# Two hybrid mixing layers with expert lookup, then two retention-style layers

A Trainium2 kernel in raw Bass, and a series of changes to it. Each change is traced through the code, then its result is given.

One `Core` object holds all SBUF buffers and one PSUM tensor `ps` of eight banks, and `build` runs `modulation`, two `first_layer` calls, `second_setup` and two `second_layer` calls. Each engine has a done counter: `op` raises it by one unless `quiet` is set, `now` gives a ticket for the current count, and `wait` turns tickets into semaphore waits; DMAs raise their own counters by 16. Hardware loops come from `seq.loop`, where a named ticket with `back=1` stands for the same instruction one trip earlier; `make` builds twice so that the second build knows these counts. In `peer`, TensorE computes query groups into banks 5 to 7, ScalarE copies them to `qT`, `route` picks experts on VectorE, GpSimd gathers their rows, and `ahead` does work for the next layer beside it.

## The inputs

The reference program's inputs, by name, type and shape:

~~~text
x: float32 [1, 256, 1024]
c: float32 [1, 1024]
ctx: float32 [1, 256, 1024]
c_ctx: float32 [1024]
norm1_g: float32 [2, 1024]
norm2_g: float32 [2, 1024]
w_mod: float32 [2, 1024, 6144]
b_mod: float32 [2, 6144]
w_in: float32 [2, 1024, 10240]
q_norm_g: float32 [2, 64]
k_norm_g: float32 [2, 64]
lam_vecs: float32 [2, 4, 64]
attn_norm_g: float32 [2, 128]
pool_w: float32 [2, 4, 256, 256]
pool_scale: float32 [2, 1024]
conv_w: float32 [2, 3, 1024]
conv_out_w: float32 [2, 1024, 1024]
w_out: float32 [2, 1024, 1024]
peer_wq: float32 [2, 1024, 2048]
peer_keys: float32 [2, 8, 2, 128, 128]
peer_u: float32 [2, 16384, 1024]
peer_v: float32 [2, 16384, 1024]
p_2: float32 [2, 1, 256, 256]
norm_g_2: float32 [2, 1024]
w_in_2: float32 [2, 1024, 4096]
ret_norm_g_2: float32 [2, 512]
q_norm_g_2: float32 [2, 128]
k_norm_g_2: float32 [2, 128]
rel_bias_2: float32 [32, 4]
w_out_2: float32 [2, 1024, 1024]
w_ple_2: float32 [2, 256, 1024]
ple_norm_g_2: float32 [2, 1024]
w_ple_gate_2: float32 [2, 1024, 1024]
~~~

## The kernel

This version passes the check below. Parts that the changes do not touch are left out, as marked.

~~~python
import math
from contextlib import ExitStack, contextmanager
import numpy as np
import concourse.bass as bass
from concourse import mybir
F32 = mybir.dt.float32
U32 = mybir.dt.uint32
ALU = mybir.AluOpType
ACT = mybir.ActivationFunctionType
AX_X = mybir.AxisListType.X
P = 128
BANK = 512
D = 1024
KC = D // P
SEQ = 256
NT = 2
N_HEADS, HEAD_DIM = 8, 64
GRID_W = 64
EPS = 1e-6
POOL_SIZES = (2, 4, 8, 16)
POOL_G = 256
K_OFF, V_OFF, POOL_OFF, CIN_OFF, GATE_OFF = 1024, 2048, 3072, 4096, 7168
N_EXPERTS, N_KEYS = 16384, 128
PEER_HEADS, TOPK = 8, 16
RET_HEADS = 4
NEG_INF = -1e30
N_BUCKETS, MAX_DISTANCE = 32, 2048
class Counter:
    def __init__(self, sem, step):
        self.sem, self.step, self.count = sem, step, 0
class Ticket:
    def __init__(self, counter, count, loops):
        self.counter, self.count, self.loops = counter, count, loops
class Loop:
    def __init__(self, name, n):
        self.name, self.n, self.reg, self.per, self.start = name, n, None, {}, {}
class Schedule:
# ... lines 38 to 40 left out
    def counter(self, name, step=1):
        c = Counter(self.ctx.enter_context(self.nc.semaphore(name)), step)
        self.counters[name] = c
        return c
    def ticket(self, counter):
        return Ticket(counter, counter.count, tuple(self.loops))
    def name(self, name, ticket):
        self.found["named"][name] = (ticket.count, [l.name for l in ticket.loops])
        return ticket
    def named(self, name, counter):
        count, loops = self.known["named"].get(name, (1, []))
        return Ticket(counter, count, tuple(l for l in self.loops if l.name in loops))
# ... lines 53 to 65 left out
    def loop(self, name, n):
        l = Loop(name, n)
        per = self.known["per"].get(name, {})
        l.per = {c: per.get(k, 0) for k, c in self.counters.items()}
        l.start = {c: c.count for c in self.counters.values()}
        with self.nc.Fori(0, n) as reg:
            l.reg = reg
            self.loops.append(l)
            yield reg
            self.loops.pop()
        self.found["per"][name] = {k: c.count - l.start[c] for k, c in self.counters.items()}
        for c in self.counters.values():
            c.count = l.start[c] + (c.count - l.start[c]) * n
# ... lines 79 to 83 left out
    def now(self):
        return self.seq.ticket(self.done)
    def wait(self, *tickets, back=0):
        for t in tickets:
            if t is not None:
                v = self.seq.value(t, back)
                if not isinstance(v, int) or v > 0:
                    self.engine.wait_ge(t.counter.sem, v)
    def op(self, method, *args, after=(), free=False, name=None, quiet=False, plain=False, **kw):
        self.wait(*after)
        if not free:
            self.wait(self.now())
        if plain:
            self.settle()
        ins = method(*args, **kw)
        if quiet:
            return None
        self.done.count += 1
        ins.then_inc(self.done.sem, 1)
        t = self.now()
        if name:
            self.seq.name(name, t)
        return t
    def settle(self):
        self.engine.sem_inc(self.settled, 1)
    def dma(self, out, in_, counter, after=()):
        self.wait(*after)
        self.engine.dma_start(out, in_).then_inc(counter.sem, 16)
        counter.count += 16
        return self.seq.ticket(counter)
class Core:
    def __init__(self, nc, ctx, known, dram):
# ... lines 116 to 138 left out
        def sb(name, *shape, dt=F32):
            return ctx.enter_context(nc.sbuf_tensor(name, [P, *shape], dt))
# ... lines 141 to 154 left out
        self.ps = ctx.enter_context(nc.psum_tensor("ps", [P, 8, BANK], F32))
        self.w_free = [None, None]
        self.bank_free = [[] for _ in range(8)]
    def ba(self, tile):
        return self.big[:, tile, 3 * D:4 * D]
    def all_now(self):
        return [e.now() for e in (self.pe, self.dve, self.act, self.pool)]
    def load_row(self, i, row, after, parts=P):
        n = row.shape[-1]
        return self.sp.dma(self.bc[0:parts, i, 0:n], row.broadcast_to((parts, n)), self.bc_landed[i], after)
    def load_weights(self, slot, src, view, after):
        for s, v in zip(src, view):
            t = self.sp.dma(v, s, self.w_landed[slot], after)
        return t
    def linear(self, name, lhs, lhs_ready, tiles, chunks, source, evacuate, kc=KC, rows=P,
# ... lines 170 to 175 left out
        for b in used:
            self.pe.wait(*self.bank_free[b])
        turns = chunks // 2
        def body(turn):
            for s in range(2):
                self.sp.wait(w_free[s])
                if turns > 1:
                    self.sp.wait(self.seq.named(f"{name}.read{s}", self.pe.done), back=1)
                chunk = (turn, s) if by_slot else (turn * 2 + s,)
                landed = self.load_weights(s, [source(*chunk)], [view[s]], ())
                self.pe.wait(landed)
                for i, tile in enumerate(tiles):
                    b = s * nb + i
                    if turns > 1:
                        self.pe.wait(self.seq.named(f"{name}.out{b}", self.evac_by.done), back=1)
                    for k in range(kc):
                        last = self.pe.op(self.nc.tensor.matmul, self.ps[0:rows, b, :], lhs(k, tile),
# ... lines 193 to 204 left out
    def transposed(self, src, src_ready, n_tiles, dst, kc=KC):
        i = 0
        for tile in range(n_tiles):
            for k0 in range(0, kc, 4):
                b = i % 8
                self.pe.wait(*src_ready, *self.bank_free[b])
                for j in range(4):
                    last = self.pe.op(self.nc.tensor.transpose, self.ps[:, b, j * P:(j + 1) * P],
                                      src(tile)[:, (k0 + j) * P:(k0 + j + 1) * P], self.ident[:, :],
                                      free=True, quiet=j < 3)
                t = self.act.op(self.nc.scalar.copy, dst[:, k0:k0 + 4, tile * P:(tile + 1) * P],
                                self.ps[:, b, :].rearrange("p (k t) -> p k t", k=4),
                                after=[last], free=True)
                self.bank_free[b] = [t]
                i += 1
        return t
# ... lines 221 to 225 left out
    def minus_half(self, n):
        return self.small[:, 0:1].broadcast_to((P, n))
# ... lines 228 to 230 left out
    def norm_modulate(self, tiles, dst, g_row, mods, rows=None):
        busy = self.all_now()
        if rows is None and g_row is not None:
            rows = self.norm_rows(g_row, mods, (0, 1, 2), busy)
        gain = None
        self.dve.wait(*busy)
        if rows is not None:
            slots, landed = rows
            self.dve.wait(*landed)
            gain, shift = self.bc[:, slots[0], :], self.bc[:, slots[2], :]
        if mods is not None:
            self.dve.op(self.nc.vector.scalar_tensor_tensor, out=gain, in0=self.bc[:, slots[1], :], scalar=1.0,
                        in1=gain, op0=ALU.add, op1=ALU.mult)
        n = len(tiles)
        junk = self.tmp[:, 0:2, :].rearrange("p a b -> p (a b)")
        self.act.wait(*busy)
        for i, tile in enumerate(tiles):
            t = self.act.op(self.nc.scalar.activation, junk, self.h[:, tile, :], ACT.Square,
                            accum_out=self.small[:, 8 + i:9 + i])
        self.dve.wait(t)
        t = self.power(None, n, 1.0 / D, EPS, 8)
        for i, tile in enumerate(tiles):
            if gain is None:
                t = self.dve.op(self.nc.vector.tensor_scalar, dst(i), self.h[:, tile, :],
                                self.small[:, 8 + i:9 + i], None, ALU.mult, after=[t])
                continue
            t = self.dve.op(self.nc.vector.scalar_tensor_tensor, out=dst(i), in0=self.h[:, tile, :],
                            scalar=self.small[:, 8 + i:9 + i], in1=gain, op0=ALU.mult, op1=ALU.mult, after=[t])
            if mods is not None:
                t = self.dve.op(self.nc.vector.tensor_tensor, dst(i), dst(i), shift, ALU.add)
        return t
# ... lines 262 to 279 left out
    def modulation(self):
        cT = self.small[:, 32:48]
        sg = self.small[:, 64:80]
        self.act.wait(self.loaded)
        self.dve.wait(self.loaded)
        self.sigmoid_parts(cT, sg, [])
        t = self.dve.op(self.nc.vector.tensor_tensor, cT, cT, sg, ALU.mult)
        flat = self.big[0:2, :, :].rearrange("p a b -> p (a b)")
        rows = [flat[:, l * 6 * D:(l + 1) * 6 * D] for l in range(2)]
        out = self.dram["mods"]
        self.evac_by = self.dve
        for l in range(2):
            b = self.sp.dma(rows[l], self.dram["b_mod"][l:l + 1, :].broadcast_to((2, 6 * D)), self.early)
        self.dve.wait(b)
        for l in range(2):
            w = self.dram["w_mod"][l].rearrange("(k p) n -> p k n", p=P)
            def evacuate(chunk, tile, bank, done):
                c = bass.ts(chunk, BANK)
                return self.dve.op(self.nc.vector.tensor_tensor, rows[l][:, c], bank, rows[l][:, c], ALU.add, after=[done])
            self.linear(f"mod{l}", lambda k, tile: cT[:, 2 * k:2 * k + 2], [t], [0], 12,
                        lambda c: w[:, :, bass.ts(c, BANK)], evacuate, rows=2)
            stored = [self.dve.now()] if l == 0 else [*stored, self.dve.now()]
        for l in range(2):
            self.sp.dma(out[l], rows[l], self.io_done, stored)
        self.sp.wait(self.seq.ticket(self.io_done))
    def norm_rope(self, l, scratch):
        busy = self.all_now()
# ... lines 307 to 309 left out
        self.dve.wait(t, *busy)
        self.pool.wait(*busy)
        v = self.nc.vector
        sq = scratch[:, :, :].rearrange("p a (s d) -> p (a s) d", d=64)
        def turn(tile):
            qk = self.big[:, tile, 0:2 * D].rearrange("p (s d) -> p s d", d=64)
            qk4 = self.big[:, tile, 0:2 * D].rearrange("p (a s d) -> p a s d", a=2, d=64)
# ... lines 317 to 337 left out
    def attention(self, l, groups):
# ... lines 339 to 362 left out
        scale = HEAD_DIM ** -0.5
        pe.wait(*[t for b in range(8) for t in self.bank_free[b]])
        act.wait(*busy)
        pool.wait(*busy)
        pool.settle()
        units = [(s, q, k_tiles) for q_tiles, k_tiles in groups for q in q_tiles for s in range(2)]
        with self.seq.loop(name, N_HEADS // 2) as pair:
# ... lines 370 to 372 left out
            for s in range(2):
                pool.wait(self.seq.named(f"{name}.turned{s}", pe.done), back=1)
                for i in range(2):
                    staged = pool.op(nc.gpsimd.tensor_copy, lanes[s]["qk"][:, i, :, :],
                                     self.big[:, :, bass.ds(pair * 256 + (i * D + s * P), P)], free=True)
                pe.wait(staged, *bank_read[s])
                for i in range(2):
                    for tl in range(4):
                        last = pe.op(nc.tensor.transpose, self.ps[:, 2 * s + i, tl * P:(tl + 1) * P],
                                     lanes[s]["qk"][:, i, tl, :], self.ident[:, :], free=True, quiet=tl < 3)
                    qk_ready[s] = act.op(nc.scalar.copy, lanes[s]["qkT"][:, i, :], self.ps[:, 2 * s + i, :],
                                         after=[last], free=True)
                self.seq.name(f"{name}.turned{s}", last)
                bank_read[s] = [qk_ready[s]]
            e_read, a_read = [dve.now()] * 2, [pe.now()] * 2
            def scores(n):
                s, q, k_tiles = units[n]
                b, width, k0 = 2 * ((n + 2) % 4), len(k_tiles) * P, k_tiles[0] * P
                pe.wait(qk_ready[s], *bank_read[b // 2])
                qkT = lanes[s]["qkT"]
                for i in range(2):
                    half = slice(64 * i, 64 * i + 64)
                    last = pe.op(nc.tensor.matmul, self.ps[:, b + i, 0:width], qkT[half, 0, q * P:(q + 1) * P],
                                 qkT[half, 1, k0:k0 + width], start=True, stop=True, free=True)
                return last
            def exponentials(n, scored):
                st, b, width = sets[n % 2], 2 * ((n + 2) % 4), len(units[n][2]) * P
                dve.op(v.reduce_max, st["m"][:, 0:2], self.ps[:, b:b + 2, 0:width], AX_X, after=[scored])
                t = dve.op(v.tensor_scalar, st["m"][:, 0:2], st["m"][:, 0:2], -scale, None, ALU.mult)
                for i in range(2):
                    t = act.op(nc.scalar.activation, st["e"][:, i, 0:width], self.ps[:, b + i, 0:width], ACT.Exp,
                               bias=st["m"][:, i:i + 1], scale=scale, accum_out=st["m"][:, 2 + i:3 + i],
                               after=[t, e_read[n % 2]], free=True)
                return t
            def combine(n, exp_done):
                st, width = sets[n % 2], len(units[n][2]) * P
                m = st["m"]
                dve.op(v.reciprocal, m[:, 4:6], m[:, 2:4], after=[exp_done])
                e1 = st["e"][:, 1, 0:width]
                dve.op(v.tensor_scalar, e1, e1, m[:, 5:6], lam[:, 2:3], ALU.mult, ALU.mult)
                t = dve.op(v.scalar_tensor_tensor, out=st["a"][:, 0:width], in0=st["e"][:, 0, 0:width],
                           scalar=m[:, 4:5], in1=e1, op0=ALU.mult, op1=ALU.add, after=[a_read[n % 2]])
                e_read[n % 2] = t
                return t
            def turned(n, combined):
                st, b, nk = sets[n % 2], 2 * ((n + 2) % 4), len(units[n][2])
                pe.wait(combined)
                for j in range(nk):
                    last = pe.op(nc.tensor.transpose, self.ps[:, b, j * P:(j + 1) * P],
                                 st["a"][:, j * P:(j + 1) * P], self.ident[:, :], free=True, quiet=j < nk - 1)
                a_read[n % 2] = last
                return act.op(nc.scalar.copy, st["aT"][:, 0:nk * P], self.ps[:, b, 0:nk * P], after=[last], free=True)
            def outputs(n, aT_ready):
                s, q, k_tiles = units[n]
                st, b, nk = sets[n % 2], 2 * ((n + 2) % 4), len(k_tiles)
                pe.wait(aT_ready)
                for j, kt in enumerate(k_tiles):
                    last = pe.op(nc.tensor.matmul, self.ps[:, b + 1, 0:P], st["aT"][:, j * P:(j + 1) * P],
                                 self.big[:, kt, bass.ds(pair * 256 + (2 * D + s * P), P)],
                                 start=j == 0, stop=j == nk - 1, free=True, quiet=j < nk - 1)
                t = act.op(nc.scalar.copy, self.big[:, q, bass.ds(pair * 256 + s * P, P)], self.ps[:, b + 1, 0:P],
                           after=[last], free=True)
                bank_read[b // 2] = [t]
            n_units = len(units)
            exp_done = [exponentials(n, scores(n)) for n in range(2)]
            for n in range(n_units):
                scored = scores(n + 2) if n + 2 < n_units else None
                combined = combine(n, exp_done[n])
                if n:
                    outputs(n - 1, aT)
                aT = turned(n, combined)
                if n + 2 < n_units:
                    exp_done.append(exponentials(n + 2, scored))
            outputs(len(units) - 1, aT)
        for b in range(8):
            self.bank_free[b] = [self.act.now(), self.dve.now()]
        self.w_free = [self.pe.now(), self.pe.now()]
        self.sp.wait(*self.all_now())
        n = 2 * len(groups)
        self.dve.op(v.tensor_scalar, g, g, 1.0 - lam_init, None, ALU.mult, after=[t_g, self.act.now()])
        sq = self.tmp[:, 0:2, :].rearrange("p a (s d) -> p (a s) d", d=P)
        ss = self.small[:, 256:264]
# ... lines 455 to 461 left out
        return self.dve.now()
    def gated(self, name, l, branch, tiles, product, product_ready, first, scale_row=None,
              beside=None):
        nc, v = self.nc, self.nc.vector
        w = self.dram["w_in"][l].rearrange("(k p) n -> p k n", p=P)
        n = len(tiles)
        for c in range(2):
            cols = slice(c * BANK, (c + 1) * BANK)
            slot = 1 if product else c
            gate_w = self.w[slot][:, :].rearrange("p (k n) -> p k n", k=KC)
            self.sp.wait(self.w_free[slot])
            t1 = self.load_weights(slot, [w[:, :, GATE_OFF + branch * D + c * BANK:GATE_OFF + branch * D + (c + 1) * BANK]], [gate_w], ())
            t0 = product(c, None, None) if product else None
            gate_bank = [i if product else (i + n * c) % 8 for i in range(n)]
            gate_done = [None] * n
            for i, tile in enumerate(tiles):
                self.pe.wait(t1, *self.bank_free[gate_bank[i]])
                for k in range(KC):
                    last = self.pe.op(nc.tensor.matmul, self.ps[:, gate_bank[i], :], self.xT[:, k, tile * P:(tile + 1) * P],
# ... lines 481 to 483 left out
            for i, tile in enumerate(tiles):
# ... lines 485 to 487 left out
                if product:
                    b = 4 + i
                    self.pe.wait(t0, *product_ready, *self.bank_free[b])
                    last = product(c, tile, self.ps[:, b, :])
                    self.w_free[0] = last
# ... lines 493 to 508 left out
    def conv(self, l, streams, beside):
# ... lines 510 to 520 left out
        for b in range(6):
            self.pe.wait(*self.bank_free[b])
        name = f"conv{l}"
        wst = self.small[:, 312:320]
        with self.seq.loop(name, KC // 2) as turn:
            for s in range(2):
                self.sp.wait(w_free[s])
                self.sp.wait(self.seq.named(f"{name}.read{s}", self.pe.done), back=1)
                landed = self.load_weights(
                    s, [w[:, :, bass.ds(turn * 256 + (CIN_OFF + g * D + s * P), P)] for g in range(3)],
                    [view[s][:, :, g, :] for g in range(3)], ())
                self.pe.wait(landed)
                self.pe.wait(self.seq.named(f"{name}.out{s}", self.dve.done), back=1)
                for g in (2, 0, 1):
                    for k in range(KC):
# ... lines 536 to 556 left out
            beside(turn)
    def conv_out(self, l, streams, ready, beside=None):
        convT = self.bb[:, 0:KC * BANK].rearrange("p (k t) -> p k t", k=KC)
        ow = self.dram["conv_out_w"][l].rearrange("(k p) n -> p k n", p=P)
        out_w = self.w[0][:, :].rearrange("p (k n) -> p k n", k=KC)
        def product(c, tile, bank):
            if tile is None:
                self.sp.wait(self.w_free[0])
                return self.load_weights(0, [ow[:, :, c * BANK:(c + 1) * BANK]], [out_w], ())
            for k in range(KC):
# ... lines 567 to 570 left out
    def pool_mix(self, l, streams, rows_free):
# ... lines 572 to 579 left out
        def evacuate(c, tile, bank, done):
            return self.act.op(nc.scalar.copy, self.ba(tile)[:, c * BANK:(c + 1) * BANK], bank, after=[done], free=True)
# ... lines 582 to 587 left out
        for cc in range(KC):
            self.pe.wait(*self.bank_free[cc])
            for st in range(streams):
                for j in range(2):
# ... lines 592 to 597 left out
        def product(c, tile, bank):
            if tile is None:
                if c:
                    return None
                self.sp.wait(self.w_free[0])
                return self.load_weights(0, [self.dram["pool_w"][l].rearrange("g (k p) n -> p g k n", p=P)[:, g] for g in range(4)],
                                         [pw[:, g] for g in range(4)], ())
# ... lines 605 to 611 left out
        return self.gated(f"pool_gate{l}", l, 1, tiles, product, [self.act.now()], False, self.bc[:, 3, :])
    def residual(self, name, w_dram, lhsT, ready, tiles, gate_rows):
        nc, v = self.nc, self.nc.vector
        w = w_dram.rearrange("(k p) n -> p k n", p=P)
# ... lines 616 to 624 left out
    def first_layer(self, l):
# ... lines 626 to 629 left out
        def mod_row(s):
            return lambda i: mods[l, s:s + 1, i * D:(i + 1) * D]
# ... lines 632 to 651 left out
        def lhs(k, tile):
            return self.xT[:, k, tile * P:(tile + 1) * P]
        def project(name, tiles, first, chunks):
            def evacuate(c, tile, bank, done):
                return self.act.op(nc.scalar.copy, self.big[:, tile, bass.ds(c * BANK + first * BANK, BANK)], bank,
# ... lines 657 to 704 left out
    def aheadT(self):
        return self.merged[:, 2:4, :].rearrange("p a b -> p (a b)").rearrange("p (k t) -> p k t", k=KC)
    def ahead(self, turn):
        nc, v, pe, act, dve, named = self.nc, self.nc.vector, self.pe, self.act, self.dve, self.seq.named
        xT, w = self.aheadT(), self.dram["w_in"][1].rearrange("(k p) n -> p k n", p=P)
        proj_w = self.w[0][:, :].rearrange("p (k n) -> p k n", k=KC)
        conv_w = self.w[1][:, 0:3 * D].rearrange("p (k g n) -> p k g n", k=KC, g=3)
        cols = bass.ds(turn * BANK, BANK)
        self.sp.wait(named("ahead.proj_read", pe.done), back=1)
        proj_landed = self.load_weights(0, [w[:, :, cols]], [proj_w], ())
        self.sp.wait(named("ahead.conv_read", pe.done), back=1)
        conv_landed = self.load_weights(1, [w[:, :, bass.ds(turn * P + (CIN_OFF + g * D), P)] for g in range(3)],
                                        [conv_w[:, :, g, :] for g in range(3)], ())
        yield
        pe.wait(proj_landed)
        pe.wait(named("ahead.convolved", dve.done), back=1)
        done = [None] * 2
        for i in range(2):
# ... lines 723 to 736 left out
        yield from products(2)
        act.wait(named("ahead.proj_written", self.proj_stored), back=1)
        for i in range(2):
            copied = act.op(nc.scalar.copy, self.tmp2[:, i, :], self.ps[:, 6 + i, :], after=[done[i]], free=True)
# ... lines 741 to 743 left out
        self.seq.name("ahead.proj_written", t)
        act.wait(named("ahead.convolved", dve.done), back=1)
        c_c = act.op(nc.scalar.copy, self.tmp2[:, 3, 0:SEQ], place[2], after=[products.last], free=True)
        pe.wait(copied)
# ... lines 748 to 758 left out
        for j in (1, 2):
            dve.op(v.scalar_tensor_tensor, out=y, in0=z[:, j:j + SEQ], scalar=taps[:, j:j + 1], in1=y,
                   op0=ALU.mult, op1=ALU.add)
            yield
        dve.wait(named("ahead.conv_written", self.conv_stored), back=1)
        t = dve.op(v.tensor_tensor, self.tmp2[:, 2, SEQ:2 * SEQ], y, place[1], ALU.mult, name="ahead.convolved")
        yield
        t = act.dma(self.dram["ahead_conv"][bass.ds(turn, 1), :, :].rearrange("a p t -> p (a t)"),
                    self.tmp2[:, 2, SEQ:2 * SEQ], self.conv_stored, [t])
        self.seq.name("ahead.conv_written", t)
    def peer(self, l, stream, mod_row, rows, beside=None):
        nc, v = self.nc, self.nc.vector
        name = f"peer{l}{stream}"
        xn = self.merged[:, 0:2, :]
        self.norm_modulate([2 * stream, 2 * stream + 1], lambda i: xn[:, i, :],
                           self.dram["norm2_g"][l:l + 1, :], lambda i: mod_row(3 + i), rows)
        xT = self.tmp2[:, :, :].rearrange("p a b -> p (a b)").rearrange("p (k t) -> p k t", k=KC)
        ready = self.transposed(lambda t: xn[:, t, :], [self.dve.now()], 2, xT)
        busy = self.all_now()
        for e in (self.pe, self.dve, self.act, self.pool):
            e.wait(*busy)
        keys = self.bc[:, 3:6, :].rearrange("p a b -> p (a b)")[:, 0:18 * N_KEYS]
        w = self.dram["peer_wq"][l].rearrange("(k p) n -> p k n", p=P)
        view = [self.w[s][:, :].rearrange("p (k n) -> p k n", k=KC) for s in range(2)]
        qT = self.bb[:, :]
        qT4 = self.bb[:, 0:16 * 256].rearrange("p (t g n) -> p t g n", t=2, g=16)
        bank_read = {5: None, 6: None, 7: None}
        def queries(c):
            s = c % 2
            landed = q_landed[c]
            self.pe.wait(landed, ready)
            for g in range(4):
                b = 5 + (4 * c + g) % 3
                self.pe.wait(bank_read[b])
                for k in range(KC):
                    last = self.pe.op(nc.tensor.matmul, self.ps[:, b, 0:256], view[s][:, k, g * P:(g + 1) * P],
                                      xT[:, k, :], start=k == 0, stop=k == KC - 1, free=True, quiet=k < KC - 1)
                bank_read[b] = self.act.op(nc.scalar.copy, qT4[:, :, 4 * c + g, :],
                                           self.ps[:, b, 0:256].rearrange("p (t n) -> p t n", t=2), after=[last], free=True)
            self.w_free[s] = last
        def load_queries(c):
            return self.load_weights(c % 2, [w[:, :, c * BANK:(c + 1) * BANK]], [view[c % 2]], [self.w_free[c % 2]])
        q_landed = [load_queries(0), load_queries(1)]
        t_keys = self.sp.dma(keys[:, 0:16 * N_KEYS], self.dram["keysT"][l], self.bc_landed[3], busy)
        t_keys = self.sp.dma(keys[:, 16 * N_KEYS:], self.dram["keysT"][l][:, 0:2 * N_KEYS], self.bc_landed[3])
        t_gate = self.load_row(0, mod_row(5), busy)
        queries(0)
        q_landed.append(load_queries(2))
        if beside:
            self.dve.op(v.memset, self.bc[:, 5, BANK:BANK + SEQ + 2], 0.0, after=busy)
        ring = self.big[:, :, :].rearrange("p a (b c) -> p (a b) c", c=2 * D)
        flat = self.xT[:, :, :].rearrange("p k n -> p (k n)")
        diag = flat[:, 0:1024].rearrange("p (e n) -> p e n", e=8)
        cand, cand2 = flat[:, 1024:1280], flat[:, 1280:1536]
        hot = flat[:, 1536:2048].rearrange("p (i k j) -> p i k j", i=2, k=TOPK)
        hot2 = flat[:, 2048:2560].rearrange("p (i k j) -> p i k j", i=2, k=TOPK)
        s2 = flat[:, 2560:2816]
# ... lines 816 to 824 left out
        idx, pos = self.smallu[:, 0:32], self.smallu[:, 32:48]
        pos2 = flat[:, 3072 + 400:3072 + 432].bitcast(U32)
        eidx = [self.smallu[:, 64 + 16 * u:80 + 16 * u] for u in range(2)]
        junk = [self.tmp[:, 2 * i:2 * i + 2, :].rearrange("p a b -> p (a b)") for i in range(2)]
        dots = []
        xc = self.ps[:, 0:2, :].rearrange("p a b -> p (a b)")
        acc = [self.ps[:, 2, :], self.ps[:, 3, :]]
        score = self.ps[:, 4, 0:256]
        dve, act, pe, pool = self.dve, self.act, self.pe, self.pool
        dve.wait(t_gate)
        pe.wait(t_keys)
        routed = [None] * 2
        def route(step, key_col, u):
            t = act.op(nc.scalar.copy, qs, qT[:, bass.ds(step * 256, 256)], after=[pe.now(), act.now()], free=True)
            pe.wait(t, dve.now())
            for i in range(2):
                last = pe.op(nc.tensor.matmul, score[:, i * P:(i + 1) * P], qs[:, i * P:(i + 1) * P],
                             keys[:, bass.ds(key_col + i * P, P)], start=True, stop=True, free=True)
            yield
            for i in range(2):
                s = score[:, i * P:(i + 1) * P]
                b = best[:, 16 * i:16 * i + 16]
                ix = idx[:, 16 * i:16 * i + 16]
                yield from self.top16(s, s2[:, i * P:(i + 1) * P], b, ix, [last])
                yield
            dve.op(v.tensor_copy, idxf, idx)
            c3 = cand.rearrange("p (a b) -> p a b", a=TOPK)
            dve.op(v.tensor_tensor, c3, best[:, 0:16].unsqueeze(2).broadcast_to((P, 16, 16)),
                   best[:, 16:32].unsqueeze(1).broadcast_to((P, 16, 16)), ALU.add)
            yield
            yield from self.top16(cand, cand2, top, pos)
            yield
            dve.op(v.tensor_scalar, zr[:, 0:1], top[:, 0:1], -1.0, None, ALU.mult)
            t = act.op(nc.scalar.activation, ez, top, ACT.Exp, bias=zr[:, 0:1], accum_out=zr[:, 1:2],
                       after=[dve.now()], free=True)
            dve.op(v.tensor_scalar, pos2[:, 0:16], pos, 4, None, ALU.logical_shift_right)
            dve.op(v.tensor_scalar, pos2[:, 16:32], pos, 15, None, ALU.bitwise_and)
            dve.op(v.tensor_copy, ab, pos2)
            yield
            ab4 = ab.rearrange("p (i k) -> p i k", i=2).unsqueeze(3).broadcast_to((P, 2, TOPK, TOPK))
            io4 = self.iota.unsqueeze(1).unsqueeze(1).broadcast_to((P, 2, TOPK, TOPK))
            ix4 = idxf.rearrange("p (i j) -> p i j", i=2).unsqueeze(2).broadcast_to((P, 2, TOPK, TOPK))
            dve.op(v.tensor_tensor, hot, ab4, io4, ALU.is_equal)
            dve.op(v.tensor_tensor, hot2, hot, ix4, ALU.mult)
            yield
            dve.op(v.reduce_sum, row.rearrange("p (i k) -> p i k", i=2), hot2, AX_X)
            dve.op(v.tensor_scalar, row[:, 0:16], row[:, 0:16], float(N_KEYS), float(l * N_EXPERTS), ALU.mult, ALU.add)
            dve.op(v.tensor_tensor, eidx[u], row[:, 0:16], row[:, 16:32], ALU.add, after=[pool.now()])
            dve.op(v.reciprocal, zr[:, 2:3], zr[:, 1:2], after=[t])
            routed[u] = dve.op(v.tensor_scalar, gates[u], ez, zr[:, 2:3], 0.5, ALU.mult, ALU.mult)
            if u == 0:
                self.seq.name(f"{name}.routed0", routed[0])
        def fetch(k, u):
            slot = k % 8
            nc.gpsimd.indirect_dma_start(ring[:, slot, :], None, self.dram["uv"],
                                         bass.IndirectOffsetOnAxis(eidx[u][:, k:k + 1], 0)).then_inc(self.gathered[slot].sem, 16)
            self.gathered[slot].count += 16
            return self.seq.ticket(self.gathered[slot])
        RING = 8
        LAG = 2
        def dot(u, k, landed):
            x = hid[u][:, k:k + 1]
            t = dve.op(v.tensor_tensor_reduce, out=junk[k % 2], in0=ring[:, k % RING, 0:D], in1=xc, scale=1.0,
# ... lines 888 to 895 left out
        def spread(u, k, gelu_done, free):
            dve.wait(free[0], back=free[1])
            return dve.op(v.tensor_scalar, diag[:, k % RING, :], self.ident[:, :], wt[u][:, k:k + 1],
                          gates[u][:, k:k + 1], ALU.mult, ALU.mult, after=[gelu_done], free=True)
# ... lines 900 to 906 left out
        def head(u, free, routed_at, routing, side):
            gelu_done = [None] * TOPK
            pool.wait(routed_at[0], back=routed_at[1])
            for k in range(TOPK + LAG):
                if k < TOPK:
                    pool.wait(free[k % RING][0], back=free[k % RING][1])
                    pool.settle()
                    gelu_done[k] = dot(u, k, fetch(k, u))
                if k >= LAG:
                    e = k - LAG
                    free[e % RING] = (add(u, e, spread(u, e, gelu_done[e], free[e % RING])), 0)
                if k >= 2:
                    next(routing, None)
                    if u:
                        next(side, None)
                next(side, None)
            for _ in routing:
                pass
        first = route(0, 0, 0)
        next(first)
        queries(1)
        q_landed.append(load_queries(3))
        for _ in first:
            pass
        queries(2)
        queries(3)
        pe.wait(act.now())
        self.sp.wait(self.pe.now())
        pool.wait(routed[0])
        with self.seq.loop(f"{name}.tiles", 2) as tile:
            for half in range(2):
                dve.op(v.tensor_copy, self.ps[:, half, :],
                       xn[:, bass.ds(tile, 1), half * BANK:(half + 1) * BANK].rearrange("p a n -> p (a n)"))
            for e in (pe, pool):
                e.wait(dve.now())
            pool.settle()
            for half in range(2):
                pe.op(nc.tensor.matmul, acc[half], self.zero[:, :], xn[:, 0, 0:BANK], start=True, stop=True,
                      free=True, skip_group_check=True)
            with self.seq.loop(f"{name}.heads", PEER_HEADS // 2) as pair:
                step = tile * PEER_HEADS + pair * 2
                dots[:] = [dve.now(), dve.now()]
                free = [(self.seq.named(f"{name}.sum1.{RING + r}", pe.done), 1) for r in range(RING)]
                last_turn = (self.seq.named(f"{name}.routed0", dve.done), 1)
# ... lines 951 to 960 left out
        for b in range(8):
            self.bank_free[b] = [dve.now()]
        self.sp.wait(*self.all_now())
    def top16(self, s, scratch, best, idx, after=()):
        v = self.nc.vector
# ... lines 966 to 971 left out
    def bias_line(self):
        nc, v = self.nc, self.nc.vector
        hot, rel = self.tmp[0:N_BUCKETS, 2, :], self.small[0:N_BUCKETS, 32:36]
        for dst, src in [(hot, self.dram["bucket_hot"]), (rel, self.dram["rel_bias_2"])]:
            t = self.sp.dma(dst, src, self.in_landed, self.all_now())
        self.pe.wait(t, *self.bank_free[0])
        t = self.pe.op(nc.tensor.matmul, self.ps[0:4, 0, :], rel, hot, start=True, stop=True, free=True)
        line = self.tmp[0:4, 3, :]
        t = self.dve.op(v.tensor_copy, line, self.ps[0:4, 0, :], after=[t])
        self.bank_free[0] = [t]
        self.sp.dma(self.dram["line"], line, self.io_done, [t])
        self.sp.wait(self.seq.ticket(self.io_done))
        self.turned = self.merged[:, 2:4, :]
        for qt in range(2):
            src = bass.AP(self.dram["line"].tensor, SEQ - (qt + 1) * P, [[1, P], [BANK, 4], [1, SEQ]])
            t = self.sp.dma(self.turned[:, qt, :].rearrange("p (h k) -> p h k", h=4), src, self.early)
        self.flip = self.small[:, 512:640]
        self.line_ready = self.sp.dma(self.flip, self.dram["flip"], self.early)
    def second_setup(self):
        nc, v = self.nc, self.nc.vector
        self.decay = self.big[:, 2, 0:2048]
        self.bias = self.big[:, 2, 2048:4096]
        self.rot2 = self.big[:, 3, 0:256].rearrange("p (a t d) -> p a t d", a=2, t=2)
        self.pT = self.big[:, 3, 256:768].rearrange("p (k n) -> p k n", k=2)
        b4 = self.bias.rearrange("p (h q k) -> p h q k", h=4, q=2)
        self.pe.wait(self.line_ready)
        for qt in range(2):
            for a in range(2):
                b = 2 * qt + a
                self.pe.wait(*self.bank_free[b])
                t = self.pe.op(nc.tensor.matmul, self.ps[:, b, :], self.flip, self.turned[:, qt, a * BANK:(a + 1) * BANK],
                               start=True, stop=True, free=True)
                t = self.act.op(nc.scalar.copy, b4[:, 2 * a:2 * a + 2, qt, :],
                                self.ps[:, b, :].rearrange("p (h k) -> p h k", h=2), after=[t, self.pool.now()], free=True)
                self.bank_free[b] = [t]
        for qt in range(2):
            self.pool.op(nc.gpsimd.affine_select, out=b4[:, :, qt, :], in_=b4[:, :, qt, :], compare_op=ALU.is_ge,
                         fill=NEG_INF, base=qt * P, pattern=[[0, 4], [-1, SEQ]], channel_multiplier=1, after=[t])
    def second_layer(self, i):
# ... lines 1011 to 1020 left out
        def lhs(k, tile):
            return self.xT[:, k, tile * P:(tile + 1) * P]
        def evacuate(c, tile, bank, done):
            return self.act.op(nc.scalar.copy, self.big[:, tile, c], bank, after=[done], free=True)
        def place(turn, s, part):
            return bass.ds(turn * 2048 + (part * 1024 + s * BANK), BANK)
        self.evac_by = self.act
# ... lines 1028 to 1037 left out
        self.dve.wait(t, gain_row, self.tables_there, qk_there, *busy)
        self.pool.wait(*busy)
        sc = self.tmp[:, 0:2, :].rearrange("p a (s d) -> p (a s) d", d=P)
        ss = self.small[:, 384:392]
# ... lines 1042 to 1087 left out
        def evacuate_e(c, tile, bank, done):
            return self.act.op(nc.scalar.copy, e[:, tile, c * BANK:(c + 1) * BANK], bank, after=[done], free=True)
# ... lines 1090 to 1103 left out
    def heads2(self, i):
# ... lines 1105 to 1107 left out
        for e in (pe, act, dve, pool):
            e.wait(*busy, *[t for b in range(8) for t in self.bank_free[b]])
        lanes = [self.w[s] for s in range(2)]
        with self.seq.loop(f"heads2_{i}", RET_HEADS // 2) as pair:
# ... lines 1112 to 1120 left out
            for s in range(2):
                B = 4 * s
                st = lanes[s][:, 0:1024].rearrange("p (a d) -> p a d", a=8)
                T = lanes[s][:, 1024:2048].rearrange("p (b n) -> p b n", b=2)
# ... lines 1125 to 1131 left out
            for s in range(2):
                B = 4 * s
                T = lanes[s][:, 1024:2048].rearrange("p (b n) -> p b n", b=2)
# ... lines 1135 to 1141 left out
            for s in range(2):
                B = 4 * s
# ... lines 1144 to 1157 left out
            for s in range(2):
                B = 4 * s
# ... lines 1160 to 1189 left out
        self.w_free = [pe.now(), pe.now()]
        self.sp.wait(*self.all_now())
def build(nc, dram, known, dumps=None):
    with ExitStack() as ctx:
        core = Core(nc, ctx, known, dram)
        core.start()
        core.modulation()
        for l in range(2):
            core.first_layer(l)
            if dumps and f"h{l}" in dumps:
                core.sp.dma(dram[f"h{l}"].rearrange("(t p) d -> p t d", p=P), core.h[:, :, :], core.io_done, core.all_now())
        core.second_setup()
        for i in range(2):
            core.second_layer(i)
            if dumps and f"s{i}" in dumps:
                core.sp.dma(dram[f"s{i}"].rearrange("(t p) d -> p t d", p=P), core.h[:, 0:2, :], core.io_done, core.all_now())
        out = dram["out"].rearrange("b (t p) d -> p (b t) d", p=P)
        core.sp.dma(out, core.h[:, 0:2, :], core.io_done, core.all_now())
        core.sp.wait(core.seq.ticket(core.io_done))
        return core.seq.found
def tables():
    f = np.float32
    out = {"ident": np.eye(P, dtype=f), "flip": np.ascontiguousarray(np.eye(P, dtype=f)[::-1])}
    n_freq = HEAD_DIM // 4
    inv = np.power(f(10000.0), (-np.arange(n_freq, dtype=f) / f(n_freq))).astype(f)
# ... lines 1215 to 1240 left out
DIRECT = ["x", "ctx", "norm1_g", "norm2_g", "w_mod", "b_mod", "w_in", "q_norm_g", "k_norm_g", "attn_norm_g", "pool_w",
          "pool_scale", "conv_out_w", "w_out", "peer_wq", "norm_g_2", "w_in_2", "ret_norm_g_2", "q_norm_g_2",
          "k_norm_g_2", "rel_bias_2", "w_out_2", "w_ple_2", "ple_norm_g_2", "w_ple_gate_2"]
def host_arrays(inputs):
    a = {n: np.ascontiguousarray(inputs[n]) for n in DIRECT}
    L = a["w_in"].shape[0]
# ... lines 1247 to 1255 left out
    a.update(tables())
    return a
def program(nc, arrays, known, dumps=None):
    dram = {n: nc.dram_tensor(f"in_{n}", a.shape, mybir.dt.from_np(a.dtype), kind="ExternalInput").ap() for n, a in arrays.items()}
    dram["mods"] = nc.dram_tensor("mods", (2, 2, 6 * D), F32).ap()
    dram["ahead"] = nc.dram_tensor("ahead", (NT, P, 4 * D), F32).ap()
    dram["ahead_conv"] = nc.dram_tensor("ahead_conv", (KC, P, SEQ), F32).ap()
    dram["line"] = nc.dram_tensor("line", (4, BANK), F32).ap()
    dram["out"] = nc.dram_tensor("out_0", (1, SEQ, D), F32, kind="ExternalOutput").ap()
    for n, s in (dumps or {}).items():
        dram[n] = nc.dram_tensor(n, s, F32, kind="ExternalOutput").ap()
    return build(nc, dram, known, dumps)
def make(new_core, arrays, dumps=None):
    known = {"per": {}, "named": {}}
    for _ in range(2):
        nc = new_core()
        known = program(nc, arrays, known, dumps)
    return nc
def kernel(**inputs):
    import concourse.bacc as bacc
    from concourse.bass_utils import run_bass_kernel_spmd
    arrays = host_arrays(inputs)
    nc = make(lambda: bacc.Bacc("TRN2", target_bir_lowering=False, num_devices=1), arrays)
    r = run_bass_kernel_spmd(nc, [{f"in_{n}": a for n, a in arrays.items()}], core_ids=[0])
    return r.results[0]["out_0"]
~~~

## The check

Each version is built for the chip and then run in the instruction-level simulator with its race detector on. The run must end, and the outputs must be finite and agree with the reference within bounds. A version can fail by a data race (a PSUM bank conflict among them), a semaphore race, a deadlock, NaN or inf, wrong values, a read of memory that it has not written, or a refusal by the build. The simulator fills memory that was never written with NaN and refuses most reads of bytes that still belong to an earlier tile.

## Change 1, to the kernel above

~~~diff
--- before.py
+++ after.py
@@ -924,13 +924,12 @@
                 pass
         first = route(0, 0, 0)
         next(first)
-        queries(1)
-        q_landed.append(load_queries(3))
+        for c in range(1, 4):
+            queries(c)
+            if c == 1:
+                q_landed.append(load_queries(3))
         for _ in first:
             pass
-        queries(2)
-        queries(3)
-        pe.wait(act.now())
         self.sp.wait(self.pe.now())
         pool.wait(routed[0])
         with self.seq.loop(f"{name}.tiles", 2) as tile:
~~~

This change issues `queries(1)` to `queries(3)` together before the rest of `first` is drained, and removes `pe.wait(act.now())`. Two things are to be checked: whether TensorE is ordered behind the ScalarE copies out of `ps` banks 5 to 7 before later matmuls write those banks, and whether `queries(3)` reads `self.w[1]` only after a load that itself waited for `queries(1)`.

`queries` puts group `4 * c + g` in bank `5 + (4 * c + g) % 3` and waits on `bank_read[b]`, which orders reuse among the groups. Groups 13, 14 and 15, in banks 6, 7 and 5, have no later `queries` matmul behind their copies. Those copies now stand on ScalarE ahead of the `ACT.Exp` that draining `first` issues, and each raises ScalarE's counter by one. The Trainium skill's page "TensorE: Matmul & The Clock Gate" gives ScalarE as strict FIFO. So `dve.op(v.reciprocal, zr[:, 2:3], zr[:, 1:2], after=[t])`, which waits for the Exp's count, waits for every copy. `routed[0]` and the copies into `xc` follow on VectorE, each waiting for VectorE's own count. TensorE then does `e.wait(dve.now())` at the head of the tiles loop, so its later matmuls are behind all copies.

`queries(1)` sets `self.w_free[1] = last`. In the same pass, `load_queries(3)` waits for that ticket and its landing becomes `q_landed[3]`, on which `queries(3)` waits. Slot 0 was reloaded by `load_queries(2)` behind `queries(0)`, so each weight slot is read only after its own load.

Verdict: it passes the check.

Result: the version passed the check.

## Change 2, on top of change 1

~~~diff
--- before.py
+++ after.py
@@ -831,11 +831,13 @@
         acc = [self.ps[:, 2, :], self.ps[:, 3, :]]
         score = self.ps[:, 4, 0:256]
         dve, act, pe, pool = self.dve, self.act, self.pe, self.pool
+        for e in (dve, act, pe, pool):
+            e.wait(*self.all_now())
         dve.wait(t_gate)
         pe.wait(t_keys)
         routed = [None] * 2
         def route(step, key_col, u):
-            t = act.op(nc.scalar.copy, qs, qT[:, bass.ds(step * 256, 256)], after=[pe.now(), act.now()], free=True)
+            t = act.op(nc.scalar.copy, qs, qT[:, bass.ds(step * 256, 256)], after=[pe.now()], free=True)
             pe.wait(t, dve.now())
             for i in range(2):
                 last = pe.op(nc.tensor.matmul, score[:, i * P:(i + 1) * P], qs[:, i * P:(i + 1) * P],
@@ -922,22 +924,17 @@
                 next(side, None)
             for _ in routing:
                 pass
-        first = route(0, 0, 0)
-        next(first)
-        for c in range(1, 4):
-            queries(c)
-            if c == 1:
-                q_landed.append(load_queries(3))
-        for _ in first:
+        self.sp.wait(self.pe.now())
+        for _ in route(0, 0, 0):
             pass
-        self.sp.wait(self.pe.now())
         pool.wait(routed[0])
         with self.seq.loop(f"{name}.tiles", 2) as tile:
+            dve.wait(*self.all_now())
             for half in range(2):
                 dve.op(v.tensor_copy, self.ps[:, half, :],
                        xn[:, bass.ds(tile, 1), half * BANK:(half + 1) * BANK].rearrange("p a n -> p (a n)"))
             for e in (pe, pool):
-                e.wait(dve.now())
+                e.wait(*self.all_now())
             pool.settle()
             for half in range(2):
                 pe.op(nc.tensor.matmul, acc[half], self.zero[:, :], xn[:, 0, 0:BANK], start=True, stop=True,
@@ -980,7 +977,7 @@
         self.bank_free[0] = [t]
         self.sp.dma(self.dram["line"], line, self.io_done, [t])
         self.sp.wait(self.seq.ticket(self.io_done))
-        self.turned = self.merged[:, 2:4, :]
+        self.turned = self.tmp2[:, :, :].rearrange("p (q a) n -> p q (a n)", q=2)
         for qt in range(2):
             src = bass.AP(self.dram["line"].tensor, SEQ - (qt + 1) * P, [[1, P], [BANK, 4], [1, SEQ]])
             t = self.sp.dma(self.turned[:, qt, :].rearrange("p (h k) -> p h k", h=4), src, self.early)
~~~

This change drains `route(0, 0, 0)` in one go, removes the loop that called `queries` for 1 to 3, adds `all_now` waits, drops `act.now()` from `route`, and places `self.turned` in `self.tmp2`. Two things are to be checked: whether every group of `qT` that `route` copies has been written, and whether `self.turned` stays intact in `self.tmp2` from `bias_line` until `second_setup` reads it.

`qT4` has 16 groups, and `queries(c)` writes groups `4 * c` to `4 * c + 3`. Only `queries(0)` is still called. `route` copies two groups per step, so step 2 takes groups 4 and 5, which nothing in this call wrote. That makes routing wrong, but wrong values show only when outputs are compared.

`self.turned` covers all 2048 columns of `self.tmp2`, which `peer` also fills through `xT`, so it survives only with no `peer` in between. `second_setup` reads it after both `first_layer` calls; the break comes earlier.

`q_landed.append(load_queries(2))` still writes `self.w[0]` and raises `w_landed[0]` by 16. The only wait on its ticket, `q_landed[2]`, was in `queries(2)`, and `all_now` covers four engines, no DMA counter. The next `peer` call's `load_queries(0)` writes `view[0]` after `self.w_free[0]`, the `queries(0)` ticket that the unread load itself waited for. Sharing SP's queue does not help: the Trainium skill's page "DMA: Bandwidth & Descriptors" says a later data write there may finish before an earlier one. The two writes of `self.w[0]` race.

Verdict: it fails with a data race.

Result: the version failed with a data race.

~~~text
RaceCondition: Single-core race (core 0)
WRITE(w0) without proper synchronization with prior op WRITE(w0) that updates w_landed0 to 608, but this WRITE only waited on w_landed0 >= 592. Both are SDMA packets (numbered per (queue, engine) ring, over the whole run, in the order their producers registered them): prior is packets on HWDGE queue of SP (qSPDynamicHW) engines 0,1,2,3,4,5,6,7,8,9,10,11,12,13,14,15 (#102 on engine 0); current is packets on HWDGE queue of SP (qSPDynamicHW) engines 0,1,2,3,4,5,6,7,8,9,10,11,12,13,14,15 (#110 on engine 0): same ring (engine 0), but no packet from #102 up to (not including) #110 carries DMB or WB, [cut]
[cut]
~~~

## Change 3, on top of change 1

~~~diff
--- before.py
+++ after.py
@@ -772,38 +772,38 @@
         xn = self.merged[:, 0:2, :]
         self.norm_modulate([2 * stream, 2 * stream + 1], lambda i: xn[:, i, :],
                            self.dram["norm2_g"][l:l + 1, :], lambda i: mod_row(3 + i), rows)
-        xT = self.tmp2[:, :, :].rearrange("p a b -> p (a b)").rearrange("p (k t) -> p k t", k=KC)
-        ready = self.transposed(lambda t: xn[:, t, :], [self.dve.now()], 2, xT)
+        ready = self.transposed(lambda t: xn[:, t, :], [self.dve.now()], 2, self.xT)
         busy = self.all_now()
-        for e in (self.pe, self.dve, self.act, self.pool):
-            e.wait(*busy)
         keys = self.bc[:, 3:6, :].rearrange("p a b -> p (a b)")[:, 0:18 * N_KEYS]
         w = self.dram["peer_wq"][l].rearrange("(k p) n -> p k n", p=P)
         view = [self.w[s][:, :].rearrange("p (k n) -> p k n", k=KC) for s in range(2)]
         qT = self.bb[:, :]
         qT4 = self.bb[:, 0:16 * 256].rearrange("p (t g n) -> p t g n", t=2, g=16)
-        bank_read = {5: None, 6: None, 7: None}
-        def queries(c):
-            s = c % 2
-            landed = q_landed[c]
-            self.pe.wait(landed, ready)
-            for g in range(4):
-                b = 5 + (4 * c + g) % 3
-                self.pe.wait(bank_read[b])
-                for k in range(KC):
-                    last = self.pe.op(nc.tensor.matmul, self.ps[:, b, 0:256], view[s][:, k, g * P:(g + 1) * P],
-                                      xT[:, k, :], start=k == 0, stop=k == KC - 1, free=True, quiet=k < KC - 1)
-                bank_read[b] = self.act.op(nc.scalar.copy, qT4[:, :, 4 * c + g, :],
-                                           self.ps[:, b, 0:256].rearrange("p (t n) -> p t n", t=2), after=[last], free=True)
-            self.w_free[s] = last
-        def load_queries(c):
-            return self.load_weights(c % 2, [w[:, :, c * BANK:(c + 1) * BANK]], [view[c % 2]], [self.w_free[c % 2]])
-        q_landed = [load_queries(0), load_queries(1)]
+        self.sp.wait(*[t for t in self.w_free if t])
+        self.pe.wait(ready)
+        self.act.wait(*busy)
+        for b in range(8):
+            self.pe.wait(*self.bank_free[b])
+        with self.seq.loop(f"{name}.q", 2) as turn:
+            for s in range(2):
+                self.sp.wait(self.seq.named(f"{name}.read{s}", self.pe.done), back=1)
+                landed = self.load_weights(s, [w[:, :, bass.ds(turn * 1024 + s * BANK, BANK)]], [view[s]], ())
+                self.pe.wait(landed)
+                for g in range(4):
+                    b = 4 * s + g
+                    self.pe.wait(self.seq.named(f"{name}.out{b}", self.act.done), back=1)
+                    for k in range(KC):
+                        last = self.pe.op(nc.tensor.matmul, self.ps[:, b, 0:256], view[s][:, k, g * P:(g + 1) * P],
+                                          self.xT[:, k, 0:256], start=k == 0, stop=k == KC - 1, free=True, quiet=k < KC - 1)
+                    t = self.act.op(nc.scalar.copy, qT4[:, :, bass.ds(turn * 8 + (4 * s + g), 1), :],
+                                    self.ps[:, b, 0:256].rearrange("p (t n) -> p t n", t=2).unsqueeze(2),
+                                    after=[last], free=True, name=f"{name}.out{b}")
+                    self.bank_free[b] = [t]
+                self.seq.name(f"{name}.read{s}", last)
+        self.w_free = [self.pe.now(), self.pe.now()]
         t_keys = self.sp.dma(keys[:, 0:16 * N_KEYS], self.dram["keysT"][l], self.bc_landed[3], busy)
         t_keys = self.sp.dma(keys[:, 16 * N_KEYS:], self.dram["keysT"][l][:, 0:2 * N_KEYS], self.bc_landed[3])
         t_gate = self.load_row(0, mod_row(5), busy)
-        queries(0)
-        q_landed.append(load_queries(2))
         if beside:
             self.dve.op(v.memset, self.bc[:, 5, BANK:BANK + SEQ + 2], 0.0, after=busy)
         ring = self.big[:, :, :].rearrange("p a (b c) -> p (a b) c", c=2 * D)
@@ -831,11 +831,13 @@
         acc = [self.ps[:, 2, :], self.ps[:, 3, :]]
         score = self.ps[:, 4, 0:256]
         dve, act, pe, pool = self.dve, self.act, self.pe, self.pool
+        for e in (dve, act, pe, pool):
+            e.wait(*self.all_now())
         dve.wait(t_gate)
         pe.wait(t_keys)
         routed = [None] * 2
         def route(step, key_col, u):
-            t = act.op(nc.scalar.copy, qs, qT[:, bass.ds(step * 256, 256)], after=[pe.now(), act.now()], free=True)
+            t = act.op(nc.scalar.copy, qs, qT[:, bass.ds(step * 256, 256)], after=[pe.now()], free=True)
             pe.wait(t, dve.now())
             for i in range(2):
                 last = pe.op(nc.tensor.matmul, score[:, i * P:(i + 1) * P], qs[:, i * P:(i + 1) * P],
@@ -922,17 +924,12 @@
                 next(side, None)
             for _ in routing:
                 pass
-        first = route(0, 0, 0)
-        next(first)
-        for c in range(1, 4):
-            queries(c)
-            if c == 1:
-                q_landed.append(load_queries(3))
-        for _ in first:
+        self.sp.wait(self.pe.now())
+        for _ in route(0, 0, 0):
             pass
-        self.sp.wait(self.pe.now())
         pool.wait(routed[0])
         with self.seq.loop(f"{name}.tiles", 2) as tile:
+            dve.wait(*self.all_now())
             for half in range(2):
                 dve.op(v.tensor_copy, self.ps[:, half, :],
                        xn[:, bass.ds(tile, 1), half * BANK:(half + 1) * BANK].rearrange("p a n -> p (a n)"))
~~~

This change computes the queries in a two-turn hardware loop over all eight banks, reading `self.xT` instead of a view of `self.tmp2`, and adds `all_now` waits around `route`. Two things are to be checked: whether query matmuls finish reading `self.xT` before its `flat` views are overwritten, and whether the `read{s}` and `out{b}` tickets order the second turn's loads and matmuls behind the first's readers.

`transposed` fills columns 0 to 255 of each `k` in `self.xT`, the ones that the query matmuls read: its transposes wait for `dve.now()`, and the ScalarE copies wait for the transposes, so VectorE and TensorE are done with old contents. TensorE waits for `ready` before the query matmuls. The views in `flat` are the same bytes, and their first writer comes in `route`. Before it, `e.wait(*self.all_now())` makes all four engines wait for each other's counts, taken after the query loop, so every matmul has finished reading `self.xT`. The same wait shows ScalarE its own copies into `qT`, which covers the `act.now()` dropped from `route`.

In the loop, weight columns start at `turn * 1024 + s * BANK` and copies go to group `turn * 8 + (4 * s + g)`: two turns of eight give all 16. In turn 1, SP waits for `read{s}`, turn 0's last matmul on `self.w[s]`, and TensorE waits for the new landing. Bank `4 * s + g` is its own for each of the eight groups in a turn, and `out{b}` names the ScalarE copy that emptied it a turn earlier. Turn 0 starts behind `self.w_free` and every `bank_free`.

Verdict: it passes the check.

Result: the version passed the check.
